# RG-LRU branch of the output phase: a separate buffer for the summed scan output, earlier release of the gate buffers, and a new pacing of the second gate-projection chunks

A Trainium2 kernel in raw Bass, reviewed for correctness before it was run.

## The reference

~~~python
import jax, jax.numpy as jnp
from jax import lax
import numpy as np
D_MODEL = 4096
BATCH = 1
SEQ = 256
DEPTH = 1
D_MIX = D_MODEL
W_LRU = D_MIX // 2
W_ATT = D_MIX - W_LRU
LRU_BLOCKS = 16
LRU_BW = W_LRU // LRU_BLOCKS
CONV_W = 4
C_RG = 8.0
N_HEADS = 16
HEAD_DIM = W_ATT // N_HEADS
GRID_W = 64
WIN_R = 8
WIN_C = 16
EPS = 1e-6
D_IN = 2 * W_LRU + 4 * W_ATT
kernel_name = "hybrid_rglru_natten_parallel_heads"
def rms_norm(x, g):
    x32 = x.astype(jnp.float32)
    y = x32 * lax.rsqrt(jnp.mean(x32 * x32, axis=-1, keepdims=True) + EPS)
    return (y * g.astype(jnp.float32)).astype(x.dtype)
def _lin_combine(left, right):
    a_l, b_l = left
    a_r, b_r = right
    return a_l * a_r, a_r * b_l + b_r
def rglru_bidir(xa, conv_w, conv_b, wa, ba, wx, bx, lam):
    B, S, W = xa.shape
    xp = jnp.pad(xa, ((0, 0), (CONV_W // 2, CONV_W - 1 - CONV_W // 2), (0, 0)))
    xc = sum(xp[:, j:j + S] * conv_w[j] for j in range(CONV_W)) + conv_b
    xb = xc.reshape(B, S, LRU_BLOCKS, LRU_BW)
    r = jax.nn.sigmoid((jnp.einsum('bsnk,enkj->ebsnj', xb, wa).reshape(2, B, S, W)
                        + ba[:, None, None]).astype(jnp.float32))
    i = jax.nn.sigmoid((jnp.einsum('bsnk,enkj->ebsnj', xb, wx).reshape(2, B, S, W)
                        + bx[:, None, None]).astype(jnp.float32))
    log_a = -C_RG * r * jax.nn.softplus(-lam.astype(jnp.float32))[:, None, None]
    a = jnp.exp(log_a)
    b = jnp.sqrt(-jnp.expm1(2.0 * log_a)) * (i * xc.astype(jnp.float32)[None])
    _, h_f = lax.associative_scan(_lin_combine, (a[0], b[0]), axis=1)
    _, h_b = lax.associative_scan(_lin_combine, (a[1], b[1]), axis=1, reverse=True)
    return (h_f + h_b).astype(xa.dtype)
def neighbourhood_attention(q, k, v, rpb):
    B, S, H, Dh = q.shape
    rows = S // GRID_W
    kr = min(WIN_R, rows)
    kc = WIN_C
    scale = Dh ** -0.5
    qg = q.reshape(B, rows, GRID_W, H, Dh)
    kg = k.reshape(B, rows, GRID_W, H, Dh)
    vg = v.reshape(B, rows, GRID_W, H, Dh)
    col = jnp.arange(GRID_W)
    c_start = jnp.clip(col - kc // 2, 0, GRID_W - kc)
    col_idx = c_start[:, None] + jnp.arange(kc)
    col_off = col_idx - col[:, None] + (WIN_C - 1)
    def row_block(args):
        r, q_row = args
        r_start = jnp.clip(r - kr // 2, 0, rows - kr)
        row_idx = r_start + jnp.arange(kr)
        ridx = row_idx[:, None, None]
        cidx = col_idx[None]
        kb = kg[:, ridx, cidx]
        vb = vg[:, ridx, cidx]
        row_off = row_idx - r + (WIN_R - 1)
        bias = rpb[:, row_off[:, None, None], col_off[None]]
        bias = jnp.transpose(bias, (0, 2, 1, 3)).astype(jnp.float32)
        s = jnp.einsum('bchd,bkcwhd->bhckw', q_row, kb).astype(jnp.float32) * scale + bias
        p = jax.nn.softmax(s.reshape(B, H, GRID_W, kr * kc), axis=-1)
        p = p.reshape(B, H, GRID_W, kr, kc).astype(v.dtype)
        return jnp.einsum('bhckw,bkcwhd->bchd', p, vb)
    out = lax.map(row_block, (jnp.arange(rows), jnp.moveaxis(qg, 1, 0)))
    return jnp.moveaxis(out, 0, 1).reshape(B, S, H * Dh)
def hybrid_layer(x, cond, norm_g, w_ada, b_ada, w_in, conv_w, conv_b, lru_wa, lru_ba,
                 lru_wx, lru_bx, lru_lambda, rpb, gn_lru, gn_att, w_out):
    B, S, D = x.shape
    mod = cond @ w_ada + b_ada
    shift, scl, gate = jnp.split(mod, 3, axis=-1)
    h = rms_norm(x, norm_g) * (1.0 + scl[:, None]) + shift[:, None]
    p = h @ w_in
    cuts = [W_LRU, 2 * W_LRU, 2 * W_LRU + W_ATT, 2 * W_LRU + 2 * W_ATT, 2 * W_LRU + 3 * W_ATT]
    xa, ga, q, k, v, gb = jnp.split(p, cuts, axis=-1)
    ya = rglru_bidir(xa, conv_w, conv_b, lru_wa, lru_ba, lru_wx, lru_bx, lru_lambda)
    ya = rms_norm(ya, gn_lru) * jax.nn.silu(ga)
    yb = neighbourhood_attention(q.reshape(B, S, N_HEADS, HEAD_DIM),
                                 k.reshape(B, S, N_HEADS, HEAD_DIM),
                                 v.reshape(B, S, N_HEADS, HEAD_DIM), rpb)
    yb = rms_norm(yb, gn_att) * jax.nn.silu(gb)
    y = jnp.concatenate([ya, yb], axis=-1) @ w_out
    return x + gate[:, None] * y
def setup_inputs(seed: int = 0) -> dict:
    key = jax.random.key(seed)
    ks = jax.random.split(key, 20)
    nrm = jax.random.normal
    f32 = jnp.float32
    u = jax.random.uniform(ks[12], (DEPTH, 2, W_LRU), f32, 0.9, 0.999)
    a0 = u ** (1.0 / C_RG)
    return {
        "x": nrm(ks[0], (BATCH, SEQ, D_MODEL), f32),
        "c": nrm(ks[1], (BATCH, D_MODEL), f32),
        "norm_g": 1.0 + 0.01 * nrm(ks[2], (DEPTH, D_MODEL), f32),
        "w_ada": nrm(ks[3], (DEPTH, D_MODEL, 3 * D_MODEL), f32) * (0.5 * D_MODEL ** -0.5),
        "b_ada": 0.01 * nrm(ks[4], (DEPTH, 3 * D_MODEL), f32),
        "w_in": nrm(ks[5], (DEPTH, D_MODEL, D_IN), f32) * D_MODEL ** -0.5,
        "conv_w": nrm(ks[6], (DEPTH, CONV_W, W_LRU), f32) * CONV_W ** -0.5,
        "conv_b": 0.01 * nrm(ks[7], (DEPTH, W_LRU), f32),
        "lru_wa": nrm(ks[8], (DEPTH, 2, LRU_BLOCKS, LRU_BW, LRU_BW), f32) * LRU_BW ** -0.5,
        "lru_ba": 0.01 * nrm(ks[9], (DEPTH, 2, W_LRU), f32),
        "lru_wx": nrm(ks[10], (DEPTH, 2, LRU_BLOCKS, LRU_BW, LRU_BW), f32) * LRU_BW ** -0.5,
        "lru_bx": 0.01 * nrm(ks[11], (DEPTH, 2, W_LRU), f32),
        "lru_lambda": jnp.log(a0) - jnp.log1p(-a0),
        "rpb": 0.1 * nrm(ks[13], (DEPTH, N_HEADS, 2 * WIN_R - 1, 2 * WIN_C - 1), f32),
        "gn_lru": 1.0 + 0.01 * nrm(ks[14], (DEPTH, W_LRU), f32),
        "gn_att": 1.0 + 0.01 * nrm(ks[15], (DEPTH, W_ATT), f32),
        "w_out": nrm(ks[16], (DEPTH, D_MIX, D_MODEL), f32) * D_MIX ** -0.5,
        "final_g": 1.0 + 0.01 * nrm(ks[17], (D_MODEL,), f32),
    }
def reference(x, c, norm_g, w_ada, b_ada, w_in, conv_w, conv_b, lru_wa, lru_ba, lru_wx,
              lru_bx, lru_lambda, rpb, gn_lru, gn_att, w_out, final_g):
    cond = jax.nn.silu(c)
    for l in range(DEPTH):
        x = hybrid_layer(x, cond, norm_g[l], w_ada[l], b_ada[l], w_in[l], conv_w[l], conv_b[l],
                         lru_wa[l], lru_ba[l], lru_wx[l], lru_bx[l], lru_lambda[l], rpb[l],
                         gn_lru[l], gn_att[l], w_out[l])
    return rms_norm(x, final_g)
_drawn_inputs = setup_inputs
def setup_inputs(seed=0):
    import zlib
    import numpy as np
    out = dict(_drawn_inputs(seed))
    spreads = {}
    factors = {'norm_g': 8.0,
     'b_ada': 6.088,
     'conv_b': 8.0,
     'lru_wa': 3.927,
     'lru_ba': 64.0,
     'lru_bx': 64.0,
     'rpb': 7.263,
     'gn_lru': 62.898,
     'gn_att': 62.475,
     'final_g': 31.851}
    for name, (base, spread) in spreads.items():
        noise = np.random.default_rng([zlib.crc32(name.encode()), seed]).standard_normal(out[name].shape)
        drawn = base * np.exp(spread * noise) if base else spread * noise
        out[name] = __import__('jax').numpy.asarray(drawn.astype(out[name].dtype))
    for name, factor in factors.items():
        out[name] = (out[name] * factor).astype(out[name].dtype)
    return out
~~~

## The kernel before

This version passed the check below.

Parts that the change does not touch are left out, as marked.

~~~python
from concourse import mybir
import concourse.bass as bass
ALU = mybir.AluOpType
ACT = mybir.ActivationFunctionType
AX = mybir.AxisListType.X
F32 = mybir.dt.float32
F32R = mybir.dt.float32r
P = 128
D = 4096
S = 256
TOK = S // P
W = 2048
D_IN = 6 * W
NB = 16
CONV_W = 4
C_RG = 8.0
NH = 16
GW = 64
ROWS = S // GW
WIN_R, WIN_C = 8, 16
NRO = 2 * ROWS - 1
RPB_W = 2 * WIN_C - 1
RO0 = WIN_R - ROWS
EPS = 1e-6
MASK = -1e30
SCALE = float(P) ** -0.5
NSB = 4
KT = D // P // NSB
SBW = KT * P
CT = 512
NT = D_IN // CT
GK = 2
GPT = KT // GK
WCH = 2
NW = 3
NG = 3
NA = 4
TPI = 3
NI = NT // TPI
API = 8
APS = NI * API
GSB = NT * GPT
NCO = D // CT
GPO = W // P // GK
GOUT = 2 * NCO * GPO
QB, KB, VB, GB, XB, GA = 8, 12, 16, 20, 0, 4
LAST = [QB, KB, VB, QB + 1, KB + 1, VB + 1, QB + 2, KB + 2, VB + 2, QB + 3, KB + 3, VB + 3,
        GB, GB + 1, GB + 2, GB + 3, 0, 1, 2, 3, GA, GA + 1, GA + 2, GA + 3]
C_C, C_NG, C_BSH, C_BSC = 0, 32, 64, 96
C_CW, C_CB, C_GNL, C_BA = 128, 192, 208, 224
C_BX, C_LAM, C_GNA = 256, 288, 320
NPAR = 336
def build(nc, x, c, norm_g, w_ada, b_ada, w_in, conv_w, conv_b, lru_wa, lru_ba, lru_wx, lru_bx,
          lru_lambda, rpb, gn_lru, gn_att, w_out, final_g, out):
    top = [(nc.sbuf_base + 31) // 32 * 32]
    def region(size):
        at = top[0]
        top[0] += (size + 31) // 32 * 32
        assert top[0] <= nc.sbuf_usable_end, top[0]
        return at
    def place(name, shape, at, dt=F32):
        return nc.alloc_sbuf_tensor_at(name, [P] + shape, dt, offset=at)
    def sem(name):
        return nc.alloc_semaphore(name)
    TB = TOK * CT * 4
    at_p = region(NT * TB)
    at_h = region(2 * KT * S * 4)
    at_h32 = region(KT * S * 4 + 32)
    at_xs = region(TOK * SBW * 4)
    at_mod = region(2 * SBW * 4)
    at_wst = region(NW * WCH * GK * CT * 4)
    at_ast = region(NA * SBW * 4)
    at_whi = region(NG * GK * CT * 4)
    at_wlo = region(NG * GK * CT * 4)
    proj = place("proj", [NT, TOK, CT], at_p)
    h_hi = place("h_hi", [KT, S], at_h, F32R)
    h_lo = place("h_lo", [KT, S], at_h + KT * S * 4, F32R)
    xs = place("xs", [TOK, SBW], at_xs)
    h32 = place("h32", [KT, S], at_h32)
    mod = place("mod", [2, SBW], at_mod)
    w_st = place("w_st", [NW, WCH, GK, CT], at_wst)
    a_st = place("a_st", [NA, SBW], at_ast)
    w_hi = place("w_hi", [NG, GK, CT], at_whi, F32R)
    w_lo = place("w_lo", [NG, GK, CT], at_wlo, F32R)
    xfull = place("xfull", [TOK, D], at_p)
    xsq = place("xsq", [TOK, D], at_p + TOK * D * 4)
    maskfill = place("maskfill", [GW * NH * NRO * GW // P], at_p + GB * TB)
    qkT = place("qkT", [2, S], at_xs)
    prob = place("prob", [2, TOK, S], at_xs + 2048)
    probT = place("probT", [2, S], at_xs + 6144)
    bias = place("bias", [2, TOK, S], at_h32)
    sig = place("sig", [TOK, CT], at_h32 + 4096)
    yB_hi = place("yB_hi", [NH, S], at_p + KB * TB, F32R)
    yB_lo = place("yB_lo", [NH, S], at_p + VB * TB, F32R)
    yA_hi = place("yA_hi", [NB, S], at_p + GA * TB, F32R)
    yA_lo = place("yA_lo", [NB, S], at_p + XB * TB, F32R)
    yA = place("yA", [NB, S], at_p + XB * TB)
    XPAD = S + 4
    xaT = place("xaT", [2, XPAD], at_h)
    gaS = place("gaS", [2, S], at_h + 2080)
    xc = place("xc", [2, 2, S], at_h + 4128)
    hsq = place("hsq", [2, S], at_h + 8224)
    hacc = place("hacc", [2, S], at_h + 10272)
    rv = place("rv", [2, 2, S], at_h + 12320)
    ib = place("ib", [2, 2, S], at_h + 16416)
    wa_ = place("wa_", [2, 2, S], at_h + 20512)
    fing = place("fing", [D], at_h)
    xres = place("xres", [2, TOK, CT], at_h32)
    mod2 = place("mod2", [2, SBW], at_xs)
    at_gw = region(4096)
    gate_wt = [place("gate_wt0", [2, 2, 2, P], at_gw), place("gate_wt1", [2, 2, 2, P], at_p + (GB + 3) * TB)]
    ident = place("ident", [P], region(512))
    ones = place("ones", [P], region(512))
    par_rows = place("par_rows", [3, P], at_gw)
    par = place("par", [NPAR], region(NPAR * 4))
    cond = place("cond", [32], region(128))
    mcols = place("mcols", [3, KT], region(96))
    coef = place("coef", [2, 32], region(256))
    tl = place("tl", [5, 32], region(640))
    st = place("st", [64], region(256))
    fss = place("fss", [TOK, NCO], region(64))
    mx = place("mx", [2, TOK], region(32))
    es = place("es", [4, TOK], region(32))
    ST_SS, ST_RT, ST_R, ST_EPS, ST_B, ST_BR, ST_A, ST_AR, ST_F, ST_FR = 0, 2, 4, 6, 8, 10, 12, 14, 16, 18
    banks = [nc.alloc_psum_tensor(f"bank{i}", [P, 512], F32) for i in range(8)]
    acc = [banks[0:2], banks[2:4], banks[4:6]]
    side = [banks[6], banks[7], banks[4], banks[5]]
    bias_img = nc.dram_tensor("bias_img", (GW, NH, NRO, GW), F32, kind="Internal").ap()
    w_landed = [sem(f"w_landed{i}") for i in range(NW)]
    a_landed = [sem(f"a_landed{i}") for i in range(NA)]
    hi_ready, lo_ready, gran_used = sem("hi_ready"), sem("lo_ready"), sem("gran_used")
    evac_done, evac_B_done, ada_step = sem("evac_done"), sem("evac_B_done"), sem("ada_step")
    mod_ps, mod_cols, xs_landed, xs_scaled = sem("mod_ps"), sem("mod_cols"), sem("xs_landed"), sem("xs_scaled")
    xT_ps, h32_ready, hh_ready, hl_ready = sem("xT_ps"), sem("h32_ready"), sem("hh_ready"), sem("hl_ready")
    par_landed, par_ps, par_ready, cond_ready = sem("par_landed"), sem("par_ps"), sem("par_ready"), sem("cond_ready")
    consts_ready, x_landed, rstd_ready = sem("consts_ready"), sem("x_landed"), sem("rstd_ready")
    coef_ready, eps_ready = sem("coef_ready"), sem("eps_ready")
    mask_set, mask_stored, img_stored = sem("mask_set"), sem("mask_stored"), sem("img_stored")
    bias_landed = [sem("bias_landed0"), sem("bias_landed1")]
# ... lines 140 to 146 left out
    gwt_landed = [sem("gwt_landed0"), sem("gwt_landed1")]
    r_ready, m_ready, b_ready, sq_ready, scan_ready, h_ready, y_ready = sem("r_ready"), sem("m_ready"), sem("b_ready"), sem("sq_ready"), sem("scan_ready"), sem("h_ready"), sem("y_ready")
    a_ready, yA_hi_r, yA_lo_r, hacc_ready, ssA_ps = sem("a_ready"), sem("yA_hi_r"), sem("yA_lo_r"), sem("hacc_ready"), sem("ssA_ps")
    hsq_ready = sem("hsq_ready")
    gzero, gbias_landed, gate_bc_ps, gate_ready = sem("gzero"), sem("gbias_landed"), sem("gate_bc_ps"), sem("gate_ready")
    fing_landed, ixc_ready = sem("fing_landed"), sem("ixc_ready")
# ... lines 153 to 179 left out
    with block:
        @block.sync
        def _(sp):
            def w_in_chunk(s, i, tile_col, u, half):
                base = s * NT * 2 + 2 * u + half
                n = i * (2 * TPI) + base
                k0 = s * KT + half * WCH * GK
                src = w_in_v[:, k0:k0 + WCH * GK, bass.ds(tile_col * CT, CT)]
                if not (isinstance(n, int) and n < NW):
# ... lines 189 to 209 left out
            def step(s, i, last):
                for n in range(2 * TPI):
                    for q in ada_with(n, last):
                        ada_dma((s + 1) * APS, i, q, ada_col(s + 1, q))
                    if not (s == 0 and isinstance(i, int) and i == 0 and n < NW):
                        w_in_chunk(s, i, i * TPI + n // 2, n // 2, n % 2)
# ... lines 216 to 221 left out
            for t in range(NT):
                for half in range(2):
                    n = 2 * t + half
                    if n == 0:
                        sp.wait_ge(gbias_landed, 16)
                    for q in gate1_with(n):
                        ada_dma(NSB * APS, q // API, q % API, 2 * D + (q % 2) * SBW)
                    w_in_chunk(s, t // TPI, LAST[t], t % TPI, half)
            for n in range(GOUT // WCH):
                tile, half = n // (GPO // WCH), n % (GPO // WCH)
                wc = NSB * NT * 2 + n
                sp.wait_ge(lo_ready, wc * 2 - 4)
                k0 = (W // P if tile < NCO else 0) + half * WCH * GK
                sp.dma_start(w_st[:, wc % NW, :, :, :].rearrange("p a b n -> p (a b) n"),
                             w_out_v[:, k0:k0 + WCH * GK, (tile % NCO) * CT:(tile % NCO + 1) * CT]).then_inc(w_landed[wc % NW], 16)
# ... lines 237 to 246 left out
                for q in gate2_with(n):
                    cn = (NSB + 1) * APS + q
                    sp.wait_ge(ada_step, cn - (NA - 1))
                    j = q % (APS // 2)
                    col = 2 * D + (2 + q // (APS // 2)) * SBW
                    sp.dma_start(a_st[:, cn % NA, :], w_ada_v[:, j, col:col + SBW]).then_inc(a_landed[cn % NA], 16)
            for t in range(NCO):
# ... lines 254 to 257 left out
        def _(pool):
# ... lines 259 to 279 left out
            pool.wait_ge(mask_set, 1)
            pool.wait_ge(ada_step, APS)
            pool.dma_start(bias_img.rearrange("c h r k -> (c h r k)").rearrange("(p n) -> p n", p=P),
                           maskfill[:]).then_inc(mask_stored, 16)
            pool.wait_ge(mask_stored, 16)
            img = bias_img
            HALF = WIN_C // 2
            last_c = GW - WIN_C
            n_store = 0
            for ro in range(NRO):
# ... lines 290 to 294 left out
                ):
                    src = bass.AP(tensor=tab.tensor, offset=tab.offset + t0,
                                  ap=[[tab.ap[0][0], NH], [tstep, nc_], [1, WIN_C]])
                    at = img[c0, 0, ro, k0:k0 + 1]
                    dst = bass.AP(tensor=img.tensor, offset=at.offset,
                                  ap=[[NRO * GW, NH], [NH * NRO * GW + istep, nc_], [1, WIN_C]])
                    pool.dma_start(dst, src).then_inc(img_stored, 16)
                    n_store += 1
            for s in range(1, NSB):
                pool.wait_ge(xT_ps, 4 * s)
                pool.dma_start(xs[:], x_v[:, :, s * SBW:(s + 1) * SBW]).then_inc(xs_landed, 16)
                scale_xs(s)
            pool.wait_ge(mod_ps, NSB)
            pool.memset(mod[:], 0.0).then_inc(gzero, 1)
            pool.wait_ge(gzero, 1)
            pool.dma_start(mod[0:1, :, :].rearrange("p a n -> p (a n)"), b_gate[:, 0:2 * SBW]).then_inc(gbias_landed, 16)
            pool.wait_ge(img_stored, 16 * n_store)
            pool.wait_ge(hl_ready, 4 * NSB)
            for h in range(NH):
                if h >= 2:
                    pool.wait_ge(s_ready, 2 * (h - 1))
                for r in range(ROWS):
                    pool.dma_start(bias[(r % 2) * GW:(r % 2 + 1) * GW, h % 2, r // 2, :].rearrange("p (a n) -> p a n", a=ROWS),
                                   bias_img[:, h, ROWS - 1 - r:2 * ROWS - 1 - r, :]).then_inc(bias_landed[h % 2], 16)
            pool.wait_ge(gran_used, NSB * GSB)
            pool.memset(xaT[:], 0.0).then_inc(pad_set, 1)
            pool.memset(hacc[:], 0.0).then_inc(pad_set, 1)
            pool.wait_ge(pad_set, 2)
            pool.wait_ge(yB_lo_r, NH // 2)
            pool.memset(mod2[:], 0.0).then_inc(gzero, 1)
            pool.wait_ge(gzero, 2)
            pool.dma_start(mod2[0:1, :, :].rearrange("p a n -> p (a n)"), b_gate[:, 2 * SBW:4 * SBW]).then_inc(gbias_landed, 16)
            for g in range(NB // 2):
                for e in range(2):
                    pool.wait_ge(ri_ready, 2 * g + e + 1)
                    pool.tensor_tensor(ib[:, e, :, :], ib[:, e, :, :], xc[:, g % 2, :, :], ALU.mult).then_inc(ixc_ready, 1)
                pool.wait_ge(m_ready, g + 1)
                pool.tensor_scalar(wa_[:], wa_[:], -1.0, 1.0, ALU.mult, ALU.add).then_inc(a_ready, 1)
                pool.wait_ge(h_ready, g + 1)
                pool.tensor_tensor(hsq[:], rv[:, 0, :, :], rv[:, 0, :, :], ALU.mult).then_inc(hsq_ready, 1)
                pool.wait_ge(hsq_ready, g + 1)
                pool.tensor_tensor(hacc[:], hacc[:], hsq[:], ALU.add).then_inc(hacc_ready, 1)
                pool.wait_ge(hacc_ready, g + 1)
            pool.wait_ge(yA_lo_r, NB // 2)
            pool.wait_ge(ssA_ps, 1)
            pool.dma_start(fing[:], final_g.rearrange("(a n) -> a n", a=1).to_broadcast([P, D])).then_inc(fing_landed, 16)
            for t in range(2):
                pool.dma_start(xres[:, t, :, :], x_v[:, :, t * CT:(t + 1) * CT]).then_inc(xres_landed[t], 16)
            for t in range(NCO):
                o = out_tile(t)
                gate = (mod if t < 4 else mod2)[:, (t % 4) // 2, (t % 2) * CT:(t % 2 + 1) * CT]
                pool.wait_ge(evac_done, NSB * NT + t + 1)
                pool.wait_ge(gate_ready, t + 1)
                for tok in range(TOK):
                    pool.tensor_tensor(o[:, tok, :], o[:, tok, :], gate, ALU.mult).then_inc(pool_step, 1)
                    steps[0] += 1
                pool.wait_ge(pool_step, steps[0])
                pool.wait_ge(xres_landed[t % 2], 16 * (t // 2 + 1))
                pool.tensor_tensor(o, o, xres[:, t % 2, :, :], ALU.add).then_inc(t3_ready, 1)
                if t + 2 < NCO:
                    pool.wait_ge(t3_ready, t + 1)
                    pool.dma_start(xres[:, t % 2, :, :], x_v[:, :, (t + 2) * CT:(t + 3) * CT]).then_inc(xres_landed[t % 2], 16)
                pool.wait_ge(fss_ready, 2 * t + 2)
                if t == 0:
                    pool.wait_ge(fing_landed, 16)
                for tok in range(TOK):
                    ins = pool.tensor_tensor(o[:, tok, :], o[:, tok, :], fing[:, t * CT:(t + 1) * CT], ALU.mult)
                ins.then_inc(t4_ready, 1)
        @block.scalar
        def _(act):
            steps = [0]
            def link(ins):
                steps[0] += 1
                ins.then_inc(act_step, 1)
                act.wait_ge(act_step, steps[0])
            def dma(dst, src):
                act.dma_start(dst, src).then_inc(par_landed, 16)
            r = par_rows
            dma(r[0:32, 0, :], c.rearrange("b (n p) -> (b n) p", p=P))
# ... lines 374 to 461 left out
            for g in range(GSB):
                if g < 3:
                    for k in ((0, 1), (2,), (3,))[g]:
                        split_h(s, k)
                for h in range(NH):
                    if g == copy_qkT_at(h):
                        copy_qkT(h)
                    if g == exps_at(h):
                        exps(h)
                    if g == copy_probT_at(h):
                        copy_probT(h)
                    if g == scale_o_at(h):
                        scale_o(h)
                if g == NORM_B_AT:
                    norm_B()
                if g in range(GATE_AT, GATE_AT + 8, 2):
                    gate_sig((g - GATE_AT) // 2)
                for r in range(NH // 2):
                    if g == yBT_AT + r + NG:
                        yB_upper(r)
                c0 = s * NT * 2 + g // 2
                split_hi(s * GSB + g, c0 % NW, (c0 // NW + 1) * 16, g % 2, g % NG, True)
            def lru_transposed(g):
                act.wait_ge(xaT_ps, g + 1)
                if g == 0:
                    act.wait_ge(pad_set, 2)
                else:
                    act.wait_ge(xc_ready, g)
                act.copy(xaT[:, :, 2:2 + S], side[0][:].rearrange("p (k n) -> p k n", k=2)).then_inc(xaT_ready, 1)
            def lru_gate_sigmoid(g):
                act.wait_ge(gaT_ps, g + 1)
                if g > 0:
                    act.wait_ge(y_ready, g)
                act.activation(gaS[:], side[2][:].rearrange("p (k n) -> p k n", k=2), ACT.Sigmoid).then_inc(gsig_ready, 1)
            def lru_sigmoids(g, e):
                act.wait_ge(gate_ps, 2 * g + e + 1)
                if g >= 1:
                    act.wait_ge(y_ready, g)
                    act.wait_ge(hsq_ready, g)
                for k in range(2):
                    n = e * NB + 2 * g + k
                    act.activation(rv[:, e, k, :], side[1][:, k * S:(k + 1) * S], ACT.Sigmoid,
                                   bias=par[:, C_BA + n:C_BA + n + 1]).then_inc(r_ready, 1)
                    ins = act.activation(ib[:, e, k, :], side[3][:, k * S:(k + 1) * S], ACT.Sigmoid,
                                         bias=par[:, C_BX + n:C_BX + n + 1])
                ins.then_inc(ri_ready, 1)
            def lru_decay(g):
                act.wait_ge(r_ready, 4 * g + 4)
                act.wait_ge(coef_ready, 2)
                for e in range(2):
                    for k in range(2):
                        n = e * NB + 2 * g + k
                        act.activation(wa_[:, e, k, :], rv[:, e, k, :], ACT.Exp, scale=coef[:, 1, n:n + 1])
                        ins = act.activation(rv[:, e, k, :], rv[:, e, k, :], ACT.Tanh, scale=coef[:, 0, n:n + 1])
                ins.then_inc(v_ready, 1)
            def lru_root(g):
                act.wait_ge(m_ready, g + 1)
                act.activation(rv[:], rv[:], ACT.Sqrt).then_inc(sq_ready, 1)
            def yA_upper(g):
                act.wait_ge(y_ready, g + 1)
                if g % 2 == 0:
                    act.wait_ge(gaT_ps, g + 2)
                act.copy(yA_hi[:, 2 * g:2 * g + 2, :], yA[:, 2 * g:2 * g + 2, :]).then_inc(yA_hi_r, 1)
            def norm_A():
                act.wait_ge(ssA_ps, 1)
                act.activation(st[:, ST_AR:ST_AR + 2], side[0][:, 0:2], ACT.Sqrt,
                               bias=st[:, ST_EPS:ST_EPS + 1], scale=1.0 / W).then_inc(rA_ready, 1)
            def gate_copy(n):
                act.wait_ge(gate_bc_ps, n + 1)
                m = mod if n < 4 else mod2
                act.copy(m[:, (n % 4) // 2, (n % 2) * CT:(n % 2 + 1) * CT], side[1 + n % 3][:]).then_inc(gate_ready, 1)
            def squares(t):
                act.wait_ge(t3_ready, t + 1)
                for tok in range(TOK):
                    if t + tok > 0:
                        act.wait_ge(fss_ready, 2 * t + tok)
# ... lines 538 to 579 left out
        def _(dve):
# ... lines 581 to 588 left out
            lam = par[:, C_LAM:C_LAM + 32]
            dve.scalar_tensor_tensor(out=tl[:, 0, :], in0=lam, scalar=-1.0, in1=lam, op0=ALU.mult, op1=ALU.max).then_inc(lam_ready, 1)
            def ada(n, slot, n_land, acc_t, which, cnd, first, back):
                dve.wait_ge(a_landed[slot], n_land)
# ... lines 593 to 596 left out
                dve.scalar_tensor_tensor(out=acc_t[:, which, :], in0=a_st[:, slot, :], scalar=cnd,
                                         in1=acc_t[:, which, :], op0=ALU.mult, op1=ALU.add).then_inc(ada_step, 1)
            def ada_in(s, i, q):
                n = i * API + (s * APS + q)
                j = i * (API // 2) + q // 2
                first = isinstance(i, int) and i == 0 and q < 2
                if first and s > 0:
                    dve.wait_ge(mod_ps, s)
                cnd = cond[:, j:j + 1] if isinstance(j, int) else cond[:, bass.ds(j, 1)]
                ada(n, q % NA, (i * (API // NA) + ((s * APS + q) // NA + 1)) * 16, mod, 1 - q % 2, cnd, first, 2)
            def split_lo(gr, slot_chunk, which, slot_gr):
                dve.wait_ge(hi_ready, gr + 1)
# ... lines 609 to 614 left out
            def evac(s, t, tile, buf):
# ... lines 616 to 619 left out
                for tok in range(TOK):
                    if s == 0:
                        ins = dve.tensor_copy(proj_at(tile, tok), acc[buf][tok][:])
                    else:
                        ins = dve.tensor_tensor(proj_at(tile, tok), proj_at(tile, tok), acc[buf][tok][:], ALU.add)
                ins.then_inc(evac_done, 1)
            def mod_columns(s):
                dve.wait_ge(mod_ps, s + 1)
                b0 = s * KT
                link(dve.tensor_tensor(mcols[:, 2, :], side[0][:, 0:KT], par[:, C_BSC + b0:C_BSC + b0 + KT], ALU.add))
                dve.tensor_tensor(mcols[:, 1, :], side[0][:, KT:2 * KT], par[:, C_BSH + b0:C_BSH + b0 + KT], ALU.add).then_inc(mod_cols, 1)
                dve.scalar_tensor_tensor(out=mcols[:, 0, :], in0=mcols[:, 2, :], scalar=1.0,
                                         in1=par[:, C_NG + b0:C_NG + b0 + KT], op0=ALU.add, op1=ALU.mult).then_inc(mod_cols, 1)
                dve.wait_ge(mod_cols, 2 * s + 2)
            def modulate(s, r):
# ... lines 635 to 637 left out
                for k in range(2):
                    n = 2 * r + k
                    ins = dve.tensor_scalar(h32[:, n, :], xT_bank(s, r)[:, k * S:(k + 1) * S],
                                            mcols[:, 0, n:n + 1], mcols[:, 1, n:n + 1], ALU.mult, ALU.add)
                ins.then_inc(h32_ready, 1)
            for q in range(API):
# ... lines 644 to 653 left out
            dve.wait_ge(elam_ready, 1)
            link(dve.tensor_scalar(sr, y, 2.0, None, ALU.add))
            link(dve.reciprocal(sr, sr))
            link(dve.tensor_tensor(sr, sr, y, ALU.mult))
            link(dve.tensor_tensor(s2, sr, sr, ALU.mult))
            link(dve.tensor_scalar(pl, s2, 1.0 / 19, None, ALU.mult))
            for k in (17, 15, 13, 11, 9, 7, 5, 3):
                link(dve.scalar_tensor_tensor(out=pl, in0=pl, scalar=1.0 / k, in1=s2, op0=ALU.add, op1=ALU.mult))
            link(dve.scalar_tensor_tensor(out=pl, in0=pl, scalar=1.0, in1=sr, op0=ALU.add, op1=ALU.mult))
            link(dve.tensor_scalar(s2, lam, -1.0, 0.0, ALU.mult, ALU.max))
            link(dve.scalar_tensor_tensor(out=pl, in0=pl, scalar=2.0, in1=s2, op0=ALU.mult, op1=ALU.add))
            dve.tensor_scalar(coef[:, 0, :], pl, C_RG / 2, None, ALU.mult).then_inc(coef_ready, 1)
            dve.tensor_scalar(coef[:, 1, :], pl, -C_RG, None, ALU.mult).then_inc(coef_ready, 1)
# ... lines 667 to 700 left out
            def add_bias(h):
# ... lines 702 to 705 left out
                dve.scalar_tensor_tensor(out=prob[:, h % 2, :, :], in0=side[3][:].rearrange("p (t n) -> p t n", t=TOK),
                                         scalar=SCALE, in1=bias[:, h % 2, :, :], op0=ALU.mult, op1=ALU.add).then_inc(s_ready, 1)
                dve.wait_ge(s_ready, 2 * h + 1)
                link(dve.tensor_reduce(mx[:, h % 2, :], prob[:, h % 2, :, :], AX, ALU.max))
                dve.tensor_scalar(mx[:, h % 2, :], mx[:, h % 2, :], -1.0, None, ALU.mult).then_inc(s_ready, 1)
            def rinv(h):
# ... lines 712 to 726 left out
            for g in range(GSB):
# ... lines 728 to 733 left out
                for q in half_of(gate1_with(g // 2), g % 2):
                    if q < 2:
                        dve.wait_ge(gbias_landed, 16)
                    ada(NSB * APS + q, q % NA, ((NSB * APS + q) // NA + 1) * 16, mod, q % 2, cond[:, q // 2:q // 2 + 1], False, 2)
                for h in range(NH):
                    if g == add_bias_at(h):
# ... lines 740 to 757 left out
            def convolve(g, k):
# ... lines 759 to 762 left out
                for j in range(CONV_W):
                    n = C_CW + j * NB + b
                    src = xaT[:, k, j:j + S]
                    if j == 0:
                        ins = dve.tensor_scalar(xc[:, g % 2, k, :], src, par[:, n:n + 1], par[:, C_CB + b:C_CB + b + 1],
                                                ALU.mult, ALU.add)
                    else:
                        ins = dve.scalar_tensor_tensor(out=xc[:, g % 2, k, :], in0=src, scalar=par[:, n:n + 1],
                                                       in1=xc[:, g % 2, k, :], op0=ALU.mult, op1=ALU.add)
                    if j < CONV_W - 1:
                        link(ins)
                if k == 1:
                    ins.then_inc(xc_ready, 1)
            def gate_silu(g):
                dve.wait_ge(gsig_ready, g + 1)
                dve.tensor_tensor(gaS[:], gaS[:], side[2][:].rearrange("p (k n) -> p k n", k=2), ALU.mult).then_inc(gaS_ready, 1)
            def flat(t):
                return t[:].rearrange("p e k n -> p (e k n)")
            def decay(g):
                dve.wait_ge(v_ready, g + 1)
                dve.wait_ge(ixc_ready, 2 * g + 2)
                dve.scalar_tensor_tensor(out=flat(ib), in0=flat(wa_), scalar=1.0, in1=flat(ib), op0=ALU.add,
                                         op1=ALU.mult).then_inc(b_ready, 1)
                dve.scalar_tensor_tensor(out=flat(wa_), in0=flat(wa_), scalar=1.0, in1=flat(rv), op0=ALU.add,
                                         op1=ALU.mult).then_inc(m_ready, 1)
            def inputs(g):
                dve.wait_ge(sq_ready, g + 1)
                dve.wait_ge(b_ready, 2 * g + 1)
                dve.tensor_tensor(ib[:], ib[:], rv[:], ALU.mult).then_inc(b_ready, 1)
            def scans(g):
                dve.wait_ge(b_ready, 2 * g + 2)
                dve.wait_ge(a_ready, g + 1)
                for k in range(2):
                    dve.tensor_tensor_scan(rv[:, 0, k, :], wa_[:, 0, k, :], ib[:, 0, k, :], 0.0, ALU.mult, ALU.add).then_inc(scan_ready, 1)
                    dve.tensor_tensor_scan(rv[:, 1, k, ::-1], wa_[:, 1, k, ::-1], ib[:, 1, k, ::-1], 0.0,
                                           ALU.mult, ALU.add).then_inc(scan_ready, 1)
                dve.wait_ge(scan_ready, 4 * g + 4)
                dve.tensor_tensor(rv[:, 0, :, :], rv[:, 0, :, :], rv[:, 1, :, :], ALU.add).then_inc(h_ready, 1)
            def gated(g):
                dve.wait_ge(h_ready, g + 1)
                dve.wait_ge(gaS_ready, g + 1)
                if g % 2 == 0:
                    dve.wait_ge(xaT_ps, g + 2)
                for k in range(2):
                    b = 2 * g + k
                    ins = dve.scalar_tensor_tensor(out=yA[:, b, :], in0=rv[:, 0, k, :],
                                                   scalar=par[:, C_GNL + b:C_GNL + b + 1], in1=gaS[:, k, :],
                                                   op0=ALU.mult, op1=ALU.mult)
                ins.then_inc(y_ready, 1)
            def yA_lower(g):
                dve.wait_ge(yA_hi_r, g + 1)
                dve.tensor_tensor(yA_lo[:, 2 * g:2 * g + 2, :], yA[:, 2 * g:2 * g + 2, :],
                                  yA_hi[:, 2 * g:2 * g + 2, :].bitcast(F32), ALU.subtract).then_inc(yA_lo_r, 1)
            def evac_out(o):
                n = NSB * GSB + (o + 1) * GPO
                dve.wait_ge(gran_used, n)
                t = out_tile(o % NCO)
                if o == NCO:
                    dve.wait_ge(rA_ready, 1)
                    link(dve.reciprocal(st[:, ST_AR:ST_AR + 2], st[:, ST_AR:ST_AR + 2]))
                    dve.wait_ge(evac_B_done, NCO)
                for tok in range(TOK):
                    ins = dve.scalar_tensor_tensor(out=t[:, tok, :], in0=acc[o % 2][tok][:],
                                                   scalar=st[:, ST_AR + tok:ST_AR + tok + 1], in1=t[:, tok, :],
                                                   op0=ALU.mult, op1=ALU.add)
                ins.then_inc(evac_done, 1)
            for g in range(GOUT):
                for n in range(NB // 2):
                    k = g - LRU_STEP * n
                    if k in (4, 5):
                        convolve(n, k - 4)
                    if k == LRU_GA + 4:
                        gate_silu(n)
                    if k == LRU_G1 + 5:
                        decay(n)
                    if k == LRU_G1 + 6:
                        inputs(n)
                    if k == LRU_Y:
                        scans(n)
                        gated(n)
                    if k == LRU_Y + 3:
                        yA_lower(n)
                split_lo(NSB * GSB + g, (NSB * NT * 2 + g // 2) % NW, g % 2, g % NG)
                for q in half_of(gate2_with(g // 2), g % 2):
                    if q == 0:
                        dve.wait_ge(gbias_landed, 32)
                    cn, j = (NSB + 1) * APS + q, q % (APS // 2)
                    ada(cn, cn % NA, (cn // NA + 1) * 16, mod2, q // (APS // 2), cond[:, j:j + 1], False, 1)
                if g == GPT - 1:
                    evac(NSB - 1, NT - 1, LAST[NT - 1], (NT - 1) % 2)
# ... lines 853 to 856 left out
            dve.wait_ge(fss_ready, 2 * NCO)
            dve.tensor_reduce(st[:, ST_F:ST_F + 2], fss[:], AX, ALU.add).then_inc(fsum_ready, 1)
            dve.wait_ge(rF_ready, 1)
            link(dve.reciprocal(st[:, ST_FR:ST_FR + 2], st[:, ST_FR:ST_FR + 2]))
# ... lines 861 to 867 left out
        def _(pe):
# ... lines 869 to 884 left out
            def mod_sums(s):
                pe.wait_ge(ada_step, APS * (s + 1))
                if s == 0:
                    pe.wait_ge(par_ready, 1)
# ... lines 889 to 1023 left out
            def sum_squares_A():
                pe.wait_ge(hacc_ready, NB // 2)
                pe.wait_ge(xaT_ready, NB // 2)
                for tok in range(TOK):
                    for k in range(2):
                        ins = pe.matmul(side[0][:, tok:tok + 1], hacc[:, k, tok * P:(tok + 1) * P], ones[:, 0:1],
                                        start=(k == 0), stop=(k == 1))
                ins.then_inc(ssA_ps, 1)
            def gate_broadcast(n):
                if n == 0:
                    pe.wait_ge(ada_step, (NSB + 1) * APS)
                    pe.wait_ge(ri_ready, NB)
                    pe.wait_ge(gaS_ready, NB // 2)
                if n == 4:
                    pe.wait_ge(ada_step, (NSB + 1) * APS + APS // 2)
                if n == 6:
                    pe.wait_ge(ada_step, (NSB + 2) * APS)
                if n >= 3:
                    pe.wait_ge(gate_ready, n - 2)
# ... lines 1043 to 1066 left out
                    pe.wait_ge(yB_lo_r, k + 1)
                if o == NCO:
                    pe.wait_ge(yA_lo_r, k + 1)
                up, low = (yB_hi, yB_lo) if o < NCO else (yA_hi, yA_lo)
                granule(g % NG, up, low, GK * k, o % 2, k == 0, k == GPO - 1, NSB * GSB + g)
def qk_at(h): return 3 * h + 17
def copy_qkT_at(h): return qk_at(h) + 3
def scores_at(h): return qk_at(h) + 5
def add_bias_at(h): return scores_at(h) + 3
def exps_at(h): return add_bias_at(h) + 1
def pT_at(h): return exps_at(h) + 2
def copy_probT_at(h): return pT_at(h) + 3
def pv_at(h): return copy_probT_at(h) + 1
def rinv_at(h): return pv_at(h) + 1
def scale_o_at(h): return pv_at(h) + 3
GATE_AT = scale_o_at(NH - 1) + 1
NORM_B_AT = GATE_AT + 2
yBT_AT = GATE_AT + 1
LRU_STEP = 7
LRU_G0, LRU_G1 = 5, 9
LRU_GA = 7
LRU_Y = LRU_G1 + 7
NORM_A_AT = (NB // 2 - 1) * LRU_STEP + LRU_Y + 4
def evac_at(o): return (o + 1) * GPO + 3
def gate_bc_at(n): return NCO * GPO + (10 + n if n < 4 else 41 + (n - 4) if n < 6 else 58 + (n - 6))
def ada_with(n, last):
    share = (3, 3, 2, 0, 0, 0) if last else (2, 1, 1, 2, 1, 1)
    return list(range(sum(share[:n]), sum(share[:n + 1])))
def half_of(chunks, second):
    cut = (len(chunks) + 1) // 2
    return chunks[cut:] if second else chunks[:cut]
def gate1_with(n):
    return list(range(4 * n // 3, min(4 * (n + 1) // 3, APS)))
def gate_wt_with(g):
    return 3 * g if g < 2 else (LRU_STEP * (g - 2) + LRU_G1 + 12) // 2
def gate2_with(n):
    half = GOUT // WCH // 2
    at = [min(APS, max(0, k - 3) * 22 // (half - 3) if k < half else 22 + (k - half) * (APS - 22) // (half - 6))
          for k in (n, n + 1)]
    return list(range(*at))
_OUT = ((1, S, D), 'float32')
_NAMES = ['x', 'c', 'norm_g', 'w_ada', 'b_ada', 'w_in', 'conv_w', 'conv_b', 'lru_wa', 'lru_ba', 'lru_wx', 'lru_bx',
          'lru_lambda', 'rpb', 'gn_lru', 'gn_att', 'w_out', 'final_g']
def kernel(**inputs):
    import numpy as np
    import concourse.bacc as bacc
    from concourse.bass_utils import run_bass_kernel_spmd
    nc = bacc.Bacc("TRN2", target_bir_lowering=False, num_devices=1)
    arrays, args = {}, []
    for name in _NAMES:
        a = np.ascontiguousarray(inputs[name])
        arrays[f"in_{name}"] = a
        args.append(nc.dram_tensor(f"in_{name}", a.shape, mybir.dt.from_np(a.dtype), kind="ExternalInput").ap())
    out = nc.dram_tensor("out_0", _OUT[0], F32, kind="ExternalOutput").ap()
    build(nc, *args, out)
    r = run_bass_kernel_spmd(nc, [arrays], core_ids=[0])
    return r.results[0]["out_0"]
~~~

## The change

The forward and backward scans of a group are now summed into a buffer `hh` of their own instead of back into `rv[:, 0]`. With the sum outside `rv`, ScalarE can start the next group's sigmoids into `rv` and `ib` as soon as the sum is done, without waiting for the gated product and the square. GpSimd squares `hh` in place once the gated product has read it, and adds it to `hacc` as before. The schedule of the last 64 `w_ada` chunks is evened out: 28 instead of 22 fall in the first half of the output projection.

~~~diff
--- before.py
+++ after.py
@@ -98,9 +98,9 @@
     XPAD = S + 4
     xaT = place("xaT", [2, XPAD], at_h)
     gaS = place("gaS", [2, S], at_h + 2080)
     xc = place("xc", [2, 2, S], at_h + 4128)
-    hsq = place("hsq", [2, S], at_h + 8224)
+    hh = place("hh", [2, S], at_h + 8224)
     hacc = place("hacc", [2, S], at_h + 10272)
     rv = place("rv", [2, 2, S], at_h + 12320)
     ib = place("ib", [2, 2, S], at_h + 16416)
     wa_ = place("wa_", [2, 2, S], at_h + 20512)
@@ -329,12 +329,12 @@
                     pool.wait_ge(ri_ready, 2 * g + e + 1)
                     pool.tensor_tensor(ib[:, e, :, :], ib[:, e, :, :], xc[:, g % 2, :, :], ALU.mult).then_inc(ixc_ready, 1)
                 pool.wait_ge(m_ready, g + 1)
                 pool.tensor_scalar(wa_[:], wa_[:], -1.0, 1.0, ALU.mult, ALU.add).then_inc(a_ready, 1)
-                pool.wait_ge(h_ready, g + 1)
-                pool.tensor_tensor(hsq[:], rv[:, 0, :, :], rv[:, 0, :, :], ALU.mult).then_inc(hsq_ready, 1)
+                pool.wait_ge(y_ready, g + 1)
+                pool.tensor_tensor(hh[:], hh[:], hh[:], ALU.mult).then_inc(hsq_ready, 1)
                 pool.wait_ge(hsq_ready, g + 1)
-                pool.tensor_tensor(hacc[:], hacc[:], hsq[:], ALU.add).then_inc(hacc_ready, 1)
+                pool.tensor_tensor(hacc[:], hacc[:], hh[:], ALU.add).then_inc(hacc_ready, 1)
                 pool.wait_ge(hacc_ready, g + 1)
             pool.wait_ge(yA_lo_r, NB // 2)
             pool.wait_ge(ssA_ps, 1)
             pool.dma_start(fing[:], final_g.rearrange("(a n) -> a n", a=1).to_broadcast([P, D])).then_inc(fing_landed, 16)
@@ -495,10 +495,9 @@
                 act.activation(gaS[:], side[2][:].rearrange("p (k n) -> p k n", k=2), ACT.Sigmoid).then_inc(gsig_ready, 1)
             def lru_sigmoids(g, e):
                 act.wait_ge(gate_ps, 2 * g + e + 1)
                 if g >= 1:
-                    act.wait_ge(y_ready, g)
-                    act.wait_ge(hsq_ready, g)
+                    act.wait_ge(h_ready, g)
                 for k in range(2):
                     n = e * NB + 2 * g + k
                     act.activation(rv[:, e, k, :], side[1][:, k * S:(k + 1) * S], ACT.Sigmoid,
                                    bias=par[:, C_BA + n:C_BA + n + 1]).then_inc(r_ready, 1)
@@ -796,17 +795,19 @@
                     dve.tensor_tensor_scan(rv[:, 0, k, :], wa_[:, 0, k, :], ib[:, 0, k, :], 0.0, ALU.mult, ALU.add).then_inc(scan_ready, 1)
                     dve.tensor_tensor_scan(rv[:, 1, k, ::-1], wa_[:, 1, k, ::-1], ib[:, 1, k, ::-1], 0.0,
                                            ALU.mult, ALU.add).then_inc(scan_ready, 1)
                 dve.wait_ge(scan_ready, 4 * g + 4)
-                dve.tensor_tensor(rv[:, 0, :, :], rv[:, 0, :, :], rv[:, 1, :, :], ALU.add).then_inc(h_ready, 1)
+                if g >= 1:
+                    dve.wait_ge(hacc_ready, g)
+                dve.tensor_tensor(hh[:], rv[:, 0, :, :], rv[:, 1, :, :], ALU.add).then_inc(h_ready, 1)
             def gated(g):
                 dve.wait_ge(h_ready, g + 1)
                 dve.wait_ge(gaS_ready, g + 1)
                 if g % 2 == 0:
                     dve.wait_ge(xaT_ps, g + 2)
                 for k in range(2):
                     b = 2 * g + k
-                    ins = dve.scalar_tensor_tensor(out=yA[:, b, :], in0=rv[:, 0, k, :],
+                    ins = dve.scalar_tensor_tensor(out=yA[:, b, :], in0=hh[:, k, :],
                                                    scalar=par[:, C_GNL + b:C_GNL + b + 1], in1=gaS[:, k, :],
                                                    op0=ALU.mult, op1=ALU.mult)
                 ins.then_inc(y_ready, 1)
             def yA_lower(g):
@@ -1100,9 +1101,9 @@
 def gate_wt_with(g):
     return 3 * g if g < 2 else (LRU_STEP * (g - 2) + LRU_G1 + 12) // 2
 def gate2_with(n):
     half = GOUT // WCH // 2
-    at = [min(APS, max(0, k - 3) * 22 // (half - 3) if k < half else 22 + (k - half) * (APS - 22) // (half - 6))
+    at = [min(APS, max(0, k - 3) * 28 // (half - 3) if k < half else 28 + (k - half) * (APS - 28) // (half - 6))
           for k in (n, n + 1)]
     return list(range(*at))
 _OUT = ((1, S, D), 'float32')
 _NAMES = ['x', 'c', 'norm_g', 'w_ada', 'b_ada', 'w_in', 'conv_w', 'conv_b', 'lru_wa', 'lru_ba', 'lru_wx', 'lru_bx',
~~~

## The check

The check is the build for the chip, then a run in the instruction-level simulator with its race detector on. The run must end, and the outputs must be finite and agree with the reference within bounds. The ways it can end:

A. it passes
B. a data race: two accesses to the same memory (SBUF, PSUM or DRAM) that nothing orders, a PSUM bank conflict among them
C. a semaphore race: a wait that different increments can meet, or an increment or clear that is not ordered with a wait and can change what the wait sees
D. deadlock or hang: instructions wait on each other for ever, whether the build finds the cycle, the simulator stops, or the run times out
E. NaN or inf turns up in an output or on the way
F. wrong values: finite, but they differ from the reference by more than the check allows
G. a read of memory that was never written or still holds another tile's data, or an access out of bounds
H. the build refuses the kernel: no space, an operand or instruction that the hardware rules do not allow, or a check of the builder such as low-precision accumulation
I. the chip stops the program with an error

## The review, before the run

**`hh`.** This buffer deserves the least trust, because two engines now write it. The cycle for group g is:
- DVE writes it in `scans(g)`.
- DVE reads it in `gated(g)`, behind `dve.wait_ge(h_ready, g + 1)`.
- Pool squares it in place behind `pool.wait_ge(y_ready, g + 1)`.
- Pool adds it to `hacc` behind `hsq_ready`.
- DVE overwrites it in `scans(g+1)` behind `dve.wait_ge(hacc_ready, g)`, where g is the new index. That count means the adds of groups 0 to g-1 are finished.

Every edge is present. `y_ready` sits on the k=1 instruction of `gated`. The k=0 read is covered by in-order DVE, the same reliance as the earlier version had for `rv` and for `yA`.

**First write of `hh`.** It lies at `at_h + 8224`, 2048 bytes, exactly where `hsq` was, over old `h_lo` bytes. The first writer is now DVE rather than Pool. `scans(0)` waits `a_ready` 1, which Pool raises only after `gran_used, NSB * GSB`, so PE's reads of `h_lo` are ordered before it. `hacc` starts at 10272 with no overlap. All of `[2, S]` is written before any read.

**`rv`, `ib`, `wa_` released on `h_ready, g`.**
- `rv`: the last accesses are the scans' writes and the sum's reads. `scan_ready, 4 * g + 4` is waited before the sum, and `h_ready` rides on the sum. `gated` and Pool no longer read `rv`.
- `ib`: the scans are the last readers. Pool's `ixc` writes reach ScalarE through `decay`'s `ixc_ready` wait and then `h_ready`.
- `wa_`: Pool's affine reaches ScalarE through `a_ready` in `scans`, then `h_ready`. The direct `hsq_ready` edge was not needed.
- `gaS`: `lru_gate_sigmoid` keeps its own `y_ready` wait.

**PSUM.** `lru_sigmoids` still waits `gate_ps`. PE's later use of `side[1]` to `side[3]` for the gate broadcast still waits `ri_ready, NB` and `gaS_ready`. No bank gets a new user.

**Deadlock.** Pool's wait moves from `h_ready` to `y_ready`, both raised at the same DVE step. `gated(g)` needs `gaS_ready`, from DVE step 7g+11, before the scans at 7g+16. For even g it also needs `xaT_ps` g+2. The largest is g=6 needing 8, which exists. The new wait in `scans(g)` needs Pool's group g-1, which needs only `gated(g-1)`, earlier in DVE order. No cycle forms. `hacc_ready` 8 for `sum_squares_A` depends on DVE step 65, as before.

**Semaphores.** `h_ready` and `y_ready` are raised only by DVE, `hsq_ready` and `hacc_ready` only by Pool. Each rises once per group, so no wait can be met by a foreign increment.

**Reuse by `fing`.** The DMA over `at_h` waits `yA_lo_r` 8 and `ssA_ps`, after Pool's own `hacc_ready` 8. All reads of `hh`, `gaS` and `hacc` are finished.

**`gate2_with`.** APS=64 and half=32.
- First half: `(k-3)*28//29` puts chunk q at n = q+4 for q = 0 to 27. k=31 gives 27 and k=32 gives 28, so nothing is skipped or repeated.
- Second half: 36 chunks over 26 steps, one or two per n, reaching 64 at k=58 as before.
- SP, DVE and the slot counts use the same function and the same `cn`.
- Ring: with counts 2,1,2, SP at n waits for a chunk consumed at DVE step 2n-4. That step needs only weight chunk n-2. The former 42/26 rate was tighter.
- Consumers: chunk 31 falls at n=34 (granule 68 or 69), while `gate_broadcast(4)` is at 105. All 64 chunks are consumed by granule 115, while n=6 is at 122.
- q=0 still falls at n=4, so the `gbias_landed` 32 wait keeps its place.

**Shapes and numerics.** `hh[:, k, :]` matches the old `rv[:, 0, k, :]` in shape and dtype. The fp32 arithmetic is the same.

What remains is a use of `hsq`, or a reliance on the old waits, in lines not shown. Neither looks likely.

A 0.93, B 0.03, C 0.01, D 0.01, E 0.003, F 0.01, G 0.003, H 0.003, I 0.001.

Forecast: A

## The result

The version passed the check.

## Which parts matter

Each of these was run through the same check:

- the change without its part at lines 499 to 500 (from `act.wait_ge(y_ready, g)`) of the kernel before: passed the check
- the change without its part at lines 800 to 800 (from `dve.tensor_tensor(rv[:, 0, :, :], rv[:, 0, :, :], rv[:, 1, :, :], ALU.`) of the kernel before: read memory that it had not written, or went out of bounds ("RuntimeError: Attempt to read data for sbuf tensor hh_75 (id: 32) accessed memory that's potentially conflicting with /   - h_lo_51 (line 62, ")

## Why

The version passed, and so did the change without the new release in `lru_sigmoids`. The orderings below are read from the code. The runs show the whole set holds and what one part is for.

**The sum's new home.** `hh` starts at `at_h + 8224`, and `h_lo` covers 8192 to 16384 of the same region (`KT * S * 4` is 8192). `hh` must therefore be written in full before it is read. Its first access is `dve.tensor_tensor(hh[:], rv[:, 0, :, :], rv[:, 1, :, :], ALU.add)`, which covers all of `[2, S]`. `scans(0)` reaches it only after `a_ready` 1, which Pool raises after `pool.wait_ge(gran_used, NSB * GSB)`.

The run without that part left the sum in `rv[:, 0]` while the readers already used `hh`. The simulator refused: "Attempt to read data for sbuf tensor hh_75 (id: 32) accessed memory that's potentially conflicting with /   - h_lo_51". In code order the first such reader is `gated(0)`, because Pool's square waits for the `y_ready` that `gated` raises.

**Square in place.** `gated` reads `hh`, and Pool then overwrites it. `pool.wait_ge(y_ready, g + 1)` puts the square after the k=1 product, and the k=0 product precedes it in DVE's queue. Had the wait stayed on `h_ready`, the square could have run beside `gated` and raced with it (not run).

**The next sum over `hh`.** DVE must not overwrite it before Pool has squared and added. The new `dve.wait_ge(hacc_ready, g)` says so. The older `dve.wait_ge(a_ready, g + 1)`, earlier in the same `scans(g)`, appears to imply it already. Pool raises `a_ready` for group g only after its own `pool.wait_ge(hacc_ready, g + 1)` closed group g-1. The explicit wait was never removed on its own, so this is not run.

**Earlier release.** ScalarE may now overwrite `rv` and `ib` after `act.wait_ge(h_ready, g)`.
- The scans read `ib` and `wa_`, and the sum reads both halves of `rv`.
- The sum follows `dve.wait_ge(scan_ready, 4 * g + 4)` and carries `h_ready`, so all of these are finished.
- This is enough only because `gated` and Pool were both moved off `rv`. With either still reading `rv[:, 0]`, the next sigmoid could race with it (not run).

The run that kept `y_ready` and `hsq_ready` here also passed. The relaxed wait is an option for speed, and correctness does not need it. `gaS` is still read by `gated`, and `lru_gate_sigmoid` rightly keeps `act.wait_ge(y_ready, g)`.

**Pacing.** For k from 4 to 31, `(k - 3) * 28 // 29` equals k - 4, so chunks 0 to 27 fall one per n at n = 4 to 31. From k = 32, `28 + (k - 32) * 36 // 26` reaches 64 at k = 58. No chunk is lost or repeated. SP and DVE call the same function, so slot and count stay matched. Chunk 31 is consumed at granule 69 and `gate_broadcast(4)` comes at 105. The last chunks are at 114 and 115, and the broadcast that needs them is at 122. With 28 in the first branch and 22 still in the second, chunks would have been repeated at the joint; the other way round, n = 31 would have taken seven chunks at once (not run).

The evidence does not settle whether any of this is faster, nor what the pacing, the Pool wait and the `hacc_ready` wait each contribute, since no run isolates them.

## On a chip

No time on a chip is shown, so whether the earlier release or the pacing gains anything is open. That the k=1 product's increment also covers the k=0 read of `hh` rests on VectorE's queue being strict FIFO, as the Trainium skill's page "PSUM — Partial Sum Buffer" states; no chip run is shown.

## The review in hindsight

The forecast was right. The deciding step was the five-point cycle for `hh`, each point after the first with its wait, followed by the check that "`gated` and Pool no longer read `rv`", without which `h_ready` would not be a sufficient release of `rv`.

The first-write paragraph also found the point on which one of the runs turned. The buffer lies over old `h_lo` bytes, and its use depends on the point that "All of `[2, S]` is written before any read".

Two small gaps remain. The review presents `hacc_ready` as the edge that protects the overwrite in `scans`, without noting that `a_ready` already carries it through Pool's program order. The ring argument for the chunks compares only the second half, where "The former 42/26 rate was tighter". The first half became denser, from 22 to 28 chunks. At one chunk per n that is still easier than the second half's rate, but the review did not say so.

## What to carry to other kernels

When a result moves to its own buffer so that the old one can be released early, list every reader of the old buffer and check that each has moved or finishes before the new release, before loosening the wait. Check too that the new buffer's first access is a full write by the producer. If its bytes overlap an earlier tensor, moving the readers without the writer is a read of that tensor's data, as the run without the new sum showed. Here the later release also passed, so that wait could be judged apart from the move itself; in another kernel, check that a later release closes no cycle of waits.
